# A change to a kernel

A Trainium2 kernel in Tile. Each change is traced through the code before it is run; then its result is given, and at the end why.

## The reference

~~~python
import math
import jax, jax.numpy as jnp
from jax import lax
import numpy as np
D_MODEL = 1024
BATCH = 1
SEQ = 256
DEPTH = 4
N_MIXERS = 3
EPS = 1e-6
D_FF = 2816
CONV_WIDTH = 3
MLA_HEADS = 16
Q_LORA = 256
KV_LORA = 128
QK_NOPE = 64
QK_ROPE = 32
QK_HEAD = QK_NOPE + QK_ROPE
V_HEAD = 64
ROPE_THETA = 10000.0
Q_BLOCK = 128
SG_WIDTH = D_MODEL
SG_GROUPS = 8
SG_CHUNK = 128
N_A = (DEPTH + 2) // 3
N_B = (DEPTH + 1) // 3
N_C = DEPTH // 3
kernel_name = "hybrid_interleaved_macaron_trunk"
def rms_norm(x, g):
    xf = x.astype(jnp.float32)
    y = xf * lax.rsqrt(jnp.mean(xf * xf, axis=-1, keepdims=True) + EPS)
    return y.astype(x.dtype) * g
def swiglu(x, w_gate, w_up, w_down):
    return (jax.nn.silu(x @ w_gate) * (x @ w_up)) @ w_down
def rope(t, cos, sin):
    t1, t2 = jnp.split(t, 2, axis=-1)
    return jnp.concatenate([t1 * cos - t2 * sin, t2 * cos + t1 * sin], axis=-1)
def short_conv_mixer(x, w_in, conv_k, w_out):
    d = x.shape[-1]
    proj = x @ w_in
    b_gate, c_gate, h = proj[..., :d], proj[..., d:2 * d], proj[..., 2 * d:]
    z = c_gate * h
    conv = lax.conv_general_dilated(
        z, conv_k[:, None, :].astype(z.dtype), window_strides=(1,),
        padding=[(CONV_WIDTH - 1, 0)], dimension_numbers=("NWC", "WIO", "NWC"),
        feature_group_count=d)
    return (b_gate * conv) @ w_out
def mla_mixer(x, cos, sin, w_a, q_norm, w_uq, kv_norm, w_ukv, q_gain, k_gain, w_o):
    bsz, s, _ = x.shape
    a = x @ w_a
    c_q = a[..., :Q_LORA]
    c_kv = a[..., Q_LORA:Q_LORA + KV_LORA]
    k_pe = a[..., Q_LORA + KV_LORA:]
    q = (rms_norm(c_q, q_norm) @ w_uq).reshape(bsz, s, MLA_HEADS, QK_HEAD)
    kv = (rms_norm(c_kv, kv_norm) @ w_ukv).reshape(bsz, s, MLA_HEADS, QK_NOPE + V_HEAD)
    k_nope, v = kv[..., :QK_NOPE], kv[..., QK_NOPE:]
    k = jnp.concatenate(
        [k_nope, jnp.broadcast_to(k_pe[:, :, None, :], (bsz, s, MLA_HEADS, QK_ROPE))], axis=-1)
    q = rms_norm(q, q_gain)
    k = rms_norm(k, k_gain)
    cos_h, sin_h = cos[:, :, None, :], sin[:, :, None, :]
    q = jnp.concatenate([q[..., :QK_NOPE], rope(q[..., QK_NOPE:], cos_h, sin_h)], axis=-1)
    k = jnp.concatenate([k[..., :QK_NOPE], rope(k[..., QK_NOPE:], cos_h, sin_h)], axis=-1)
    q = q.transpose(0, 2, 1, 3)
    k = k.transpose(0, 2, 1, 3)
    v = v.transpose(0, 2, 1, 3)
    scale = QK_HEAD ** -0.5
    outs = []
    for blk in range(s // Q_BLOCK):
        q0, end = blk * Q_BLOCK, (blk + 1) * Q_BLOCK
        qb = q[:, :, q0:end]
        kb, vb = k[:, :, :end], v[:, :, :end]
        sc = jnp.einsum("bhqd,bhkd->bhqk", qb, kb).astype(jnp.float32) * scale
        mask = jnp.arange(end)[None, :] <= jnp.arange(q0, end)[:, None]
        sc = jnp.where(mask[None, None], sc, -jnp.inf)
        p = jax.nn.softmax(sc, axis=-1).astype(vb.dtype)
        outs.append(jnp.einsum("bhqk,bhkd->bhqd", p, vb))
    o = jnp.concatenate(outs, axis=2)
    o = o.transpose(0, 2, 1, 3).reshape(bsz, s, MLA_HEADS * V_HEAD)
    return o @ w_o
def spatial_gating_mixer(x, w_in, v_norm, w_s, b_s, w_out):
    bsz, s, _ = x.shape
    z = jax.nn.gelu(x @ w_in)
    u, v = z[..., :SG_WIDTH], z[..., SG_WIDTH:]
    v = rms_norm(v, v_norm)
    cg = SG_WIDTH // SG_GROUPS
    v = v.reshape(bsz, s // SG_CHUNK, SG_CHUNK, SG_GROUPS, cg)
    causal = jnp.tril(jnp.ones((SG_CHUNK, SG_CHUNK), dtype=bool))
    w_masked = jnp.where(causal[None], w_s, jnp.zeros((), w_s.dtype))
    mixed = jnp.einsum("gts,bcsgk->bctgk", w_masked, v) + b_s.T[None, None, :, :, None]
    return (u * mixed.reshape(bsz, s, SG_WIDTH)) @ w_out
def setup_inputs(seed: int = 0) -> dict:
    key = jax.random.key(seed)
    ks = jax.random.split(key, 24)
    def nrm(k, shape, fan_in):
        return jax.random.normal(k, shape, jnp.float32) * fan_in ** -0.5
    def gain(k, shape):
        return 1.0 + 0.05 * jax.random.normal(k, shape, jnp.float32)
    x = jax.random.normal(ks[0], (BATCH, SEQ, D_MODEL), jnp.float32)
    start = jax.random.randint(ks[1], (BATCH,), 0, 4096, dtype=jnp.int32)
    positions = (start[:, None] + jnp.arange(SEQ, dtype=jnp.int32)[None, :]).astype(jnp.int32)
    return {
        "x": x,
        "positions": positions,
        "norm_g": gain(ks[2], (DEPTH, 3, D_MODEL)),
        "ffn_gate": nrm(ks[3], (DEPTH, 2, D_MODEL, D_FF), D_MODEL),
        "ffn_up": nrm(ks[4], (DEPTH, 2, D_MODEL, D_FF), D_MODEL),
        "ffn_down": nrm(ks[5], (DEPTH, 2, D_FF, D_MODEL), D_FF),
        "conv_w_in": nrm(ks[6], (N_A, D_MODEL, 3 * D_MODEL), D_MODEL),
        "conv_k": nrm(ks[7], (N_A, CONV_WIDTH, D_MODEL), CONV_WIDTH),
        "conv_w_out": nrm(ks[8], (N_A, D_MODEL, D_MODEL), D_MODEL),
        "mla_w_a": nrm(ks[9], (N_B, D_MODEL, Q_LORA + KV_LORA + QK_ROPE), D_MODEL),
        "mla_q_norm": gain(ks[10], (N_B, Q_LORA)),
        "mla_w_uq": nrm(ks[11], (N_B, Q_LORA, MLA_HEADS * QK_HEAD), Q_LORA),
        "mla_kv_norm": gain(ks[12], (N_B, KV_LORA)),
        "mla_w_ukv": nrm(ks[13], (N_B, KV_LORA, MLA_HEADS * (QK_NOPE + V_HEAD)), KV_LORA),
        "mla_q_gain": gain(ks[14], (N_B, QK_HEAD)),
        "mla_k_gain": gain(ks[15], (N_B, QK_HEAD)),
        "mla_w_o": nrm(ks[16], (N_B, MLA_HEADS * V_HEAD, D_MODEL), MLA_HEADS * V_HEAD),
        "sg_w_in": nrm(ks[17], (N_C, D_MODEL, 2 * SG_WIDTH), D_MODEL),
        "sg_v_norm": gain(ks[18], (N_C, SG_WIDTH)),
        "sg_w_s": nrm(ks[19], (N_C, SG_GROUPS, SG_CHUNK, SG_CHUNK), SG_CHUNK),
        "sg_b": 1.0 + 0.1 * jax.random.normal(ks[20], (N_C, SG_GROUPS, SG_CHUNK), jnp.float32),
        "sg_w_out": nrm(ks[21], (N_C, SG_WIDTH, D_MODEL), SG_WIDTH),
    }
def reference(x, positions, norm_g, ffn_gate, ffn_up, ffn_down,
              conv_w_in, conv_k, conv_w_out,
              mla_w_a, mla_q_norm, mla_w_uq, mla_kv_norm, mla_w_ukv, mla_q_gain, mla_k_gain, mla_w_o,
              sg_w_in, sg_v_norm, sg_w_s, sg_b, sg_w_out):
    inv_freq = 1.0 / (ROPE_THETA ** (jnp.arange(0, QK_ROPE, 2, dtype=jnp.float32) / QK_ROPE))
    ang = positions.astype(jnp.float32)[..., None] * inv_freq
    cos = jnp.cos(ang).astype(x.dtype)
    sin = jnp.sin(ang).astype(x.dtype)
    ia = ib = ic = 0
    for i in range(DEPTH):
        x = x + 0.5 * swiglu(rms_norm(x, norm_g[i, 0]), ffn_gate[i, 0], ffn_up[i, 0], ffn_down[i, 0])
        hn = rms_norm(x, norm_g[i, 1])
        kind = i % N_MIXERS
        if kind == 0:
            mix = short_conv_mixer(hn, conv_w_in[ia], conv_k[ia], conv_w_out[ia])
            ia += 1
        elif kind == 1:
            mix = mla_mixer(hn, cos, sin, mla_w_a[ib], mla_q_norm[ib], mla_w_uq[ib], mla_kv_norm[ib],
                            mla_w_ukv[ib], mla_q_gain[ib], mla_k_gain[ib], mla_w_o[ib])
            ib += 1
        else:
            mix = spatial_gating_mixer(hn, sg_w_in[ic], sg_v_norm[ic], sg_w_s[ic], sg_b[ic], sg_w_out[ic])
            ic += 1
        x = x + mix
        x = x + 0.5 * swiglu(rms_norm(x, norm_g[i, 2]), ffn_gate[i, 1], ffn_up[i, 1], ffn_down[i, 1])
    return x
_drawn_inputs = setup_inputs
def setup_inputs(seed=0):
    import zlib
    import numpy as np
    out = dict(_drawn_inputs(seed))
    spreads = {}
    factors = {'mla_q_norm': 6.496,
     'mla_kv_norm': 4.813,
     'mla_q_gain': 6.925,
     'mla_k_gain': 6.985,
     'sg_v_norm': 12.716,
     'sg_b': 4.614}
    for name, (base, spread) in spreads.items():
        noise = np.random.default_rng([zlib.crc32(name.encode()), seed]).standard_normal(out[name].shape)
        drawn = base * np.exp(spread * noise) if base else spread * noise
        out[name] = __import__('jax').numpy.asarray(drawn.astype(out[name].dtype))
    for name, factor in factors.items():
        out[name] = (out[name] * factor).astype(out[name].dtype)
    return out
~~~

## The kernel

This version passes the check below. Parts that the changes do not touch are left out, as marked.

~~~python
import math
from contextlib import ExitStack
import numpy as np
import concourse.bass as bass
import concourse.tile as tile
from concourse import bass_utils, mybir
from concourse._compat import with_exitstack
from concourse.masks import make_identity
F32 = mybir.dt.float32
F32R = mybir.dt.float32r
BF16 = mybir.dt.bfloat16
I32 = mybir.dt.int32
AF = mybir.ActivationFunctionType
ALU = mybir.AluOpType
AX = mybir.AxisListType
PSUM = bass.MemoryType.PSUM
P = 128
D = 1024
SEQ = 256
NT = SEQ // P
DFF = 2816
EPS = 1e-6
DEPTH = 4
HEADS = 16
QL, KVL = 256, 128
NOPE, ROPE, VH = 64, 32, 64
QH = NOPE + ROPE
GROUPS = 8
MASKED = -(2.0 ** 100)
UNIT = 1024
# ... lines 31 to 40 stand in the diff
        self.tc, self.nc = tc, tc.nc
        self.raw_pool, self.pool = raw_pool, pool
        self.plan = []
        self.made = []
    def add(self, w, c0, width, kts, per_unit):
# ... lines 46 to 53 stand in the diff
                self.plan.append((view if k == 0 else None, len(rows), k, n, width))
    def _make(self):
        nc = self.nc
        u = len(self.made)
        view, n_rows, k, n, width = self.plan[u]
# ... lines 59 to 61 left out
        src = self.raw[:, k : k + n, :]
        hi = self.pool.tile([P, n, width], F32R, tag="whi", name=f"whi{u}")
        lo = self.pool.tile([P, n, width], F32R, tag="wlo", name=f"wlo{u}")
# ... lines 65 to 67 left out
    def get(self, u):
        while len(self.made) < min(len(self.plan), u + AHEAD):
            self._make()
        return self.made[u]
@with_exitstack
def trunk(ctx: ExitStack, tc: tile.TileContext, x, positions, norm_g, ffn_gate, ffn_up, ffn_down,
          conv_w_in, conv_k, conv_w_out, mla_w_a, mla_q_norm, mla_w_uq, mla_kv_norm, mla_w_ukv,
          mla_q_gain, mla_k_gain, mla_w_o, sg_w_in, sg_v_norm, sg_w_s, sg_b, sg_w_out, out):
    nc = tc.nc
    const = ctx.enter_context(tc.tile_pool(name="const", bufs=1))
# ... lines 78 to 84 stand in the diff
    ids = [0]
    def slot(shape, dtype=F32):
        ids[0] += 1
        return slots.tile(shape, dtype, tag="s", name=f"s{ids[0]}")
    def acc():
        ids[0] += 1
        return ps_acc.tile([P, 512], F32, tag="acc", name=f"acc{ids[0]}")
    def trp():
        ids[0] += 1
        return ps_tr.tile([P, 4, P], F32, tag="tr", name=f"tr{ids[0]}")
    def tiny(n, tag="t1", bufs=8):
# ... lines 96 to 118 stand in the diff
    cursor = [0] * NT
    def unit(t):
        u = cursor[t]
        cursor[t] += 1
        return W.get(u)
# ... lines 124 to 131 left out
    def split(src, shape, g=None):
        hi, lo = slot(shape, F32R), slot(shape, F32R)
        nc.scalar.activation(hi, src, AF.Copy)
        nc.vector.tensor_tensor(out=lo, in0=src, in1=hi.bitcast(F32), op=ALU.subtract)
        return hi, lo
    def transposed(parts):
        tr = trp()
        for n, part in enumerate(parts):
            nc.tensor.transpose(tr[: part.shape[-1], n, :], part, ident)
        return tr
# ... lines 142 to 147 stand in the diff
        nc.tensor.matmul(ps, lhsT=ah[:, k, :], rhs=wl[:, wk, cols], start=False, stop=False)
        nc.tensor.matmul(ps, lhsT=al[:, k, :], rhs=wh[:, wk, cols], start=False, stop=last)
    def linear(t, a, width, n_kt):
        ps = acc()
        k = 0
        while k < n_kt:
            w = unit(t)
            for j in range(w[2]):
                mm3(ps[:, :width], a[(k + j) // 4], w, (k + j) % 4, j, slice(0, width), k + j == 0, k + j == n_kt - 1)
            k += w[2]
            yield
        return ps
    def linear_rows(t, a, n_kt):
        ps = [acc(), acc()]
        for k in range(n_kt):
            w = unit(t)
            ak = a(k)
            for h in range(2):
                mm3(ps[h], ak, w, k % 4, 0, slice(h * 512, (h + 1) * 512), k == 0, k == n_kt - 1)
            yield
        return ps
    def rsqrt_mean(ss, n, width=1, tag="rstd"):
        m = tiny(width, "ms")
        nc.gpsimd.tensor_scalar(m, ss, 1.0 / n, EPS, op0=ALU.mult, op1=ALU.add)
        r = tiny(width, tag)
        nc.gpsimd.tensor_tensor(out=r, in0=m, in1=neg_half[:, :width], op=ALU.pow)
        return r
    def normed(t, g):
# ... lines 176 to 185 stand in the diff
            r = rsqrt_mean(ss, D)
        return a, r
    def residual(t, ps, factor):
        with tc.high_priority(offset=CHAIN):
            for h in range(2):
                part = xs[t][:, h * 512 : (h + 1) * 512]
                if factor == 1.0:
                    nc.vector.tensor_tensor(out=part, in0=ps[h], in1=part, op=ALU.add)
                else:
                    nc.vector.scalar_tensor_tensor(out=part, in0=ps[h], scalar=factor, in1=part,
                                                   op0=ALU.mult, op1=ALU.add)
# ... lines 197 to 217 stand in the diff
        for j in range(2):
            c = yield from linear(t, a, 512, D // P)
            with tc.high_priority(offset=CHAIN):
                cs = slot([P, 512])
                nc.scalar.activation(cs, c, AF.Copy, scale=r)
            hp = yield from linear(t, a, 512, D // P)
            with tc.high_priority(offset=CHAIN):
# ... lines 225 to 227 left out
                zT = slot([P, 4, P + 2])
                if t == 0:
                    nc.vector.memset(zT[:, :, 0:2], 0.0)
                else:
                    nc.vector.tensor_copy(out=zT[:, :, 0:2], in_=shared["z", t - 1, j][:, :, P : P + 2])
                nc.scalar.activation(zT[:, :, 2 : P + 2], zp, AF.Copy)
                shared["z", t, j] = zT
# ... lines 235 to 244 stand in the diff
                bs = slot([P, 512])
                nc.scalar.activation(bs, b, AF.Copy, scale=r)
                bT = transposed([bs[:, k * P : (k + 1) * P] for k in range(4)])
                m = slot([P, 4, P])
                nc.vector.tensor_tensor(out=m, in0=bT, in1=cv, op=ALU.mult)
                ms.append(split(m, [P, 4, P]))
        ps = yield from linear_rows(t, lambda k: ms[k // 4], D // P)
        residual(t, ps, 1.0)
    def spatial(t, g, ic):
        a, r = normed(t, g)
        vs, sums = [], []
        for j in range(2):
            v = yield from linear(t, a, 512, D // P)
            with tc.high_priority(offset=CHAIN):
                vv = slot([P, 512])
                nc.scalar.activation(vv, v, AF.Gelu_apprx_tanh, scale=r)
                ss = tiny(1, "ss")
                junk = slots.tile([P, 512], BF16, tag="s", name=f"junk{ids[0]}")
                nc.scalar.activation(junk, vv, AF.Square, accum_out=ss)
                vs.append(vv)
                sums.append(ss)
        with tc.high_priority(offset=CHAIN):
            total = tiny(1, "ss2")
            nc.gpsimd.tensor_tensor(out=total, in0=sums[0], in1=sums[1], op=ALU.add)
            rv = rsqrt_mean(total, D, tag="rstd2")
# ... lines 270 to 276 stand in the diff
                    nc.tensor.matmul(mp[:, k * P : (k + 1) * P], lhsT=sg_wT[j][:, k, :], rhs=vn[:, k * P : (k + 1) * P],
                                     start=True, stop=True)
                mx = slot([P, 4, P])
                nc.vector.tensor_tensor(out=mx, in0=mp.rearrange("p (k n) -> p k n", n=P),
                                        in1=sg_bT[:, 4 * j : 4 * j + 4].unsqueeze(2).broadcast_to([P, 4, P]), op=ALU.add)
                mixed.append(mx)
        ms = []
        for j in range(2):
            u = yield from linear(t, a, 512, D // P)
            with tc.high_priority(offset=CHAIN):
                us = slot([P, 512])
                nc.scalar.activation(us, u, AF.Gelu_apprx_tanh, scale=r)
                m = slot([P, 512])
                nc.vector.tensor_tensor(out=m, in0=us, in1=mixed[j].rearrange("p k n -> p (k n)"), op=ALU.mult)
                ms.append(lhs_of(m, 4))
        ps = yield from linear_rows(t, lambda k: ms[k // 4], D // P)
# ... lines 293 to 301 stand in the diff
            nc.sync.dma_start(out=ws, in_=sg_w_s[ic, 4 * j : 4 * j + 4].rearrange("g t s -> t g s"))
            wm = slot([P, 4, P])
            nc.gpsimd.affine_select(out=wm, in_=ws, compare_op=ALU.is_ge, fill=0.0, base=0,
                                    pattern=[[0, 4], [-1, P]], channel_multiplier=1)
            tr = transposed([wm[:, k, :] for k in range(4)])
# ... lines 307 to 309 left out
    sg_v_gain = sg_wT = sg_bT = None
    def prepare_rope():
        H = ROPE // 2
# ... lines 313 to 316 left out
        pos_i = const.tile([P, NT], I32, tag="pos_i", name="pos_i")
        nc.gpsimd.dma_start(out=pos_i, in_=positions[0].rearrange("(t p) -> p t", p=P), allow_slow_non_contiguous=True)
        pos = const.tile([P, NT], F32, tag="pos", name="pos")
        nc.vector.tensor_copy(out=pos, in_=pos_i)
# ... lines 321 to 327 stand in the diff
        MAGIC = 1.5 * 2.0 ** 23
        def rounded(src, scale):
            y = t_()
            nc.vector.tensor_scalar(y, src, scale, MAGIC, op0=ALU.mult, op1=ALU.add)
# ... lines 332 to 353 left out
        for n, scale in ((nA, 2 ** 20), (nB, 2 ** 9)):
# ... lines 355 to 385 left out
            nc.vector.tensor_scalar(z, y, LIM, -LIM, op0=ALU.min, op1=ALU.max)
            return z
        sin = const.tile([P, NT, H], F32, tag="sin", name="sin")
        cos = const.tile([P, NT, H], F32, tag="cos", name="cos")
# ... lines 390 to 547 stand in the diff
            for part in (1, 2, 0):
                W.add(conv_w_in[ia], part * D + j * 512, 512, range(D // P), 2)
        W.add(conv_w_out[ia], 0, D, range(D // P), 1)
    def plan_spatial(ic):
# ... lines 552 to 556 left out
    for i in range(DEPTH):
# ... lines 558 to 560 left out
        counts[kind] += 1
        blocks.append(("ffn", i, 1))
    for kind, i, j in blocks:
        {"ffn": lambda: plan_ffn(i, j), "conv": lambda: plan_conv(j), "mla": lambda: plan_mla(j),
# ... lines 565 to 608 stand in the diff
        "mla_w_a", "mla_q_norm", "mla_w_uq", "mla_kv_norm", "mla_w_ukv", "mla_q_gain", "mla_k_gain", "mla_w_o",
        "sg_w_in", "sg_v_norm", "sg_w_s", "sg_b", "sg_w_out"]
_OUT = (1, SEQ, D)
def kernel(**inputs):
    import concourse.bacc as _bacc
    nc = _bacc.Bacc("TRN2", target_bir_lowering=False, num_devices=1)
    arrays, args = {}, []
    for name in _INS:
        a = np.ascontiguousarray(inputs[name])
# ... lines 618 to 624 stand in the diff
~~~

## The check

Each version is built for the chip and then run in the instruction-level simulator with its race detector on. The run must end, and the outputs must be finite and agree with the reference within bounds. A version can fail by a data race, a semaphore race, a deadlock, NaN or inf, wrong values, a read of memory that it has not written, or a refusal by the build. The simulator fills memory that was never written with NaN and refuses most reads of bytes that still belong to an earlier tile. Tile gives a tile its slot at its first write; tiles of one tag take their slots in the order in which the code first writes them, while other ready work may be reordered; a deadlock over slots is found when the kernel is built.

## Change 1, to the kernel above

~~~diff
--- before.py
+++ after.py
@@ -31,10 +31,17 @@
 RAW = 2 * UNIT
 N_UNITS = 9
 N_RAW = 3
-N_SLOTS = 34
+N_SLOTS = 35
 AHEAD = 8
 LAG = 4
 CHAIN = 400
+SMALL = 4
+N_DRAM = 4
+N_BIG = 4
+DEEP = 2
+FIRST_LAG = 1
+RAMP = 16
+TURN = lambda nc: nc.sync
 FF_CHUNKS = [(c, min(512, DFF - c)) for c in range(0, DFF, 512)]
 class Weights:
     def __init__(self, tc, raw_pool, pool):
@@ -46,8 +53,10 @@
         v = w.rearrange("(kt p) n -> p kt n", p=P)
         per_raw = max(per_unit, (RAW // (per_unit * width)) * per_unit)
         kts = list(kts)
-        for r in range(0, len(kts), per_raw):
-            rows = kts[r : r + per_raw]
+        r = 0
+        while r < len(kts):
+            rows = kts[r : r + (per_unit if len(self.plan) < SMALL else per_raw)]
+            r += len(rows)
             view = v[:, rows[0] : rows[-1] + 1, c0 : c0 + width]
             for k in range(0, len(rows), per_unit):
                 n = min(per_unit, len(rows) - k)
@@ -78,7 +87,9 @@
     raw_pool = ctx.enter_context(tc.tile_pool(name="raw", bufs=N_RAW))
     w_pool = ctx.enter_context(tc.tile_pool(name="w", bufs=N_UNITS))
     slots = ctx.enter_context(tc.tile_pool(name="slots", bufs=N_SLOTS))
-    gains = ctx.enter_context(tc.tile_pool(name="gains", bufs=2))
+    gains = ctx.enter_context(tc.tile_pool(name="gains", bufs=1))
+    bigs = ctx.enter_context(tc.tile_pool(name="bigs", bufs=N_BIG))
+    dram = ctx.enter_context(tc.tile_pool(name="dram", bufs=N_DRAM, space=bass.MemoryType.DRAM))
     small = ctx.enter_context(tc.tile_pool(name="small", bufs=8))
     ps_acc = ctx.enter_context(tc.tile_pool(name="ps_acc", bufs=6, space=PSUM))
     ps_tr = ctx.enter_context(tc.tile_pool(name="ps_tr", bufs=2, space=PSUM))
@@ -96,23 +107,49 @@
         ids[0] += 1
         return small.tile([P, n], F32, tag=tag, name=f"{tag}_{ids[0]}", bufs=bufs)
     xs = [const.tile([P, D], F32, tag=f"x{t}", name=f"x{t}") for t in range(NT)]
-    for t in range(NT):
-        nc.scalar.dma_start(out=xs[t], in_=x[0, t * P : (t + 1) * P, :])
+    nc.sync.dma_start(out=xs[0], in_=x[0, :P, :])
     ident = const.tile([P, P], F32, tag="ident", name="ident")
     make_identity(nc, ident)
+    NK = D // P
+    n_rows = [DEPTH * 3 * NK, 2 * 3 * NK + GROUPS + QL // P + KVL // P + 2]
+    rows = [slot([P, P]) for _ in range(2)]
+    nc.scalar.dma_start(out=rows[0][: n_rows[0]], in_=norm_g.rearrange("i j (k p) -> (i j k) p", p=P))
+    nc.gpsimd.memset(rows[1], 0.0)
+    at = 0
+    for src in (conv_k.rearrange("a w (k p) -> (a w k) p", p=P), sg_b[0], mla_q_norm.rearrange("o (k p) -> (o k) p", p=P),
+                mla_kv_norm, mla_q_gain, mla_k_gain):
+        nc.gpsimd.dma_start(out=rows[1][at : at + src.shape[0], : src.shape[1]], in_=src)
+        at += src.shape[0]
+    columns = []
+    def make_columns(n):
+        tr = ps_tr.tile([P, 4, P], F32, tag="tr", name=f"columns_tr{n}")
+        nc.tensor.transpose(tr[:, 0, : n_rows[n]], rows[n][: n_rows[n]], ident[: n_rows[n], : n_rows[n]])
+        y = const.tile([P, n_rows[n]], F32, tag=f"columns{n}", name=f"columns{n}")
+        nc.vector.tensor_copy(out=y, in_=tr[:, 0, : n_rows[n]])
+        columns.append(y)
+    make_columns(0)
+    def norm_gain(i, which):
+        at = (i * 3 + which) * NK
+        return columns[0][:, at : at + NK]
+    def column(at, n):
+        return columns[1][:, at : at + n]
+    C_CONV, C_SGB, C_QN, C_KVN, C_QG, C_KG = 0, 48, 56, 58, 59, 60
+    def later_constants():
+        nonlocal causal_r, ident_r
+        make_columns(1)
+        causal = slot([P, P])
+        nc.gpsimd.memset(causal, 0.0)
+        nc.gpsimd.affine_select(out=causal, in_=causal, compare_op=ALU.is_ge, fill=MASKED, base=0,
+                                pattern=[[-1, P]], channel_multiplier=1)
+        causal_r = const.tile([P, P], F32R, tag="causal_r", name="causal_r")
+        nc.vector.tensor_copy(out=causal_r, in_=causal)
+        ident_r = const.tile([P, P], F32R, tag="ident_r", name="ident_r")
+        nc.vector.tensor_copy(out=ident_r, in_=ident)
+    causal_r = ident_r = None
     neg_half = const.tile([P, HEADS], F32, tag="neg_half", name="neg_half")
     nc.gpsimd.memset(neg_half, -0.5)
-    causal = const.tile([P, SEQ], F32, tag="causal", name="causal")
-    nc.gpsimd.memset(causal, 0.0)
-    nc.gpsimd.affine_select(out=causal, in_=causal, compare_op=ALU.is_ge, fill=MASKED, base=SEQ - P,
-                            pattern=[[-1, SEQ]], channel_multiplier=1)
-    causal_r = const.tile([P, SEQ], F32R, tag="causal_r", name="causal_r")
-    nc.vector.tensor_copy(out=causal_r, in_=causal)
-    ident_r = const.tile([P, P], F32R, tag="ident_r", name="ident_r")
-    nc.vector.tensor_copy(out=ident_r, in_=ident)
-    def gain_row(src, n, tag="gain", bufs=2):
-        ids[0] += 1
-        g = gains.tile([P, n], F32, tag=tag, name=f"{tag}_{ids[0]}", bufs=bufs)
+    def gain_row(src, n, tag="gain"):
+        g = gains.tile([P, n], F32, tag=tag, name=f"{tag}_row")
         nc.gpsimd.dma_start(out=g, in_=src.partition_broadcast(P))
         return g
     W = Weights(tc, raw_pool, w_pool)
@@ -142,6 +179,26 @@
     def lhs_of(src, n):
         tr = transposed([src[:, k * P : (k + 1) * P] for k in range(n)])
         return split(tr[:, :n, :], [P, n, P])
+    def big(shape):
+        ids[0] += 1
+        return bigs.tile(shape, F32, tag="big", name=f"big{ids[0]}")
+    def turned(z, n):
+        ids[0] += 1
+        d = dram.tile([4, 32, 4, n, 32], F32, tag="turn", name=f"turn{ids[0]}")
+        y = big([P, 4, n, 32])
+        TURN(nc).dma_start(out=d.rearrange("i a j k b -> (i a) j k b"), in_=z)
+        for j in range(4):
+            TURN(nc).dma_start(out=y[32 * j : 32 * j + 32], in_=d[:, :, j].rearrange("i a k b -> a i k b"))
+        parts = []
+        for k in range(0, n, 4):
+            m = min(4, n - k)
+            hi, lo = slot([P, m, P], F32R), slot([P, m, P], F32R)
+            src = y[:, :, k : k + m].rearrange("p i k b -> p k i b")
+            nc.scalar.activation(hi.rearrange("p k (i b) -> p k i b", b=32), src, AF.Copy)
+            nc.vector.tensor_tensor(out=lo.rearrange("p k (i b) -> p k i b", b=32), in0=src,
+                                    in1=hi.bitcast(F32).rearrange("p k (i b) -> p k i b", b=32), op=ALU.subtract)
+            parts.append((hi, lo))
+        return parts
     def mm3(ps, a, w, k, wk, cols, first, last):
         (ah, al), (wh, wl, _) = a, w
         nc.tensor.matmul(ps, lhsT=ah[:, k, :], rhs=wh[:, wk, cols], start=first, stop=False)
@@ -176,10 +233,11 @@
         a = []
         with tc.high_priority(offset=CHAIN):
             for h in range(2):
-                xg = slot([P, 512])
-                nc.vector.tensor_tensor(out=xg, in0=xs[t][:, h * 512 : (h + 1) * 512],
-                                        in1=g[:, h * 512 : (h + 1) * 512], op=ALU.mult)
-                a.append(lhs_of(xg, 4))
+                tr = transposed([xs[t][:, (4 * h + k) * P : (4 * h + k + 1) * P] for k in range(4)])
+                xg = slot([P, 4, P])
+                nc.vector.tensor_tensor(out=xg, in0=tr, in1=g[:, 4 * h : 4 * h + 4].unsqueeze(2).broadcast_to([P, 4, P]),
+                                        op=ALU.mult)
+                a.append(split(xg, [P, 4, P]))
             ss = tiny(1, "ss")
             junk = slots.tile([P, D], BF16, tag="s", name=f"junk{ids[0]}")
             nc.scalar.activation(junk, xs[t], AF.Square, accum_out=ss)
@@ -197,21 +255,26 @@
     def ffn(t, g):
         a, r = normed(t, g)
         hs = []
-        for c, w in FF_CHUNKS:
-            gate = yield from linear(t, a, w, D // P)
+        for n, (c, w) in enumerate(FF_CHUNKS):
+            gate = yield from linear(t, a, w, NK)
             with tc.high_priority(offset=CHAIN):
                 sg = slot([P, w])
                 nc.scalar.activation(sg, gate[:, :w], AF.Silu, scale=r)
-            up = yield from linear(t, a, w, D // P)
+            up = yield from linear(t, a, w, NK)
+            if n % 2 == 0:
+                k0 = 0
+                nk = (w + (FF_CHUNKS[n + 1][1] if n + 1 < len(FF_CHUNKS) else 0)) // P
+                z = big([P, 4, nk, 32])
             with tc.high_priority(offset=CHAIN):
                 h = slot([P, w])
                 nc.vector.scalar_tensor_tensor(out=h, in0=up[:, :w], scalar=r, in1=sg, op0=ALU.mult, op1=ALU.mult)
-                hs.append(lhs_of(h, w // P))
+                nc.vector.transpose(z[:, :, k0 : k0 + w // P].rearrange("p j k b -> p k j b"),
+                                    h.rearrange("p (k j b) -> p k j b", j=4, b=32))
+            k0 += w // P
+            if k0 == nk:
+                hs += turned(z, nk)
         ps = yield from linear_rows(t, lambda k: hs[k // 4], DFF // P)
         residual(t, ps, 0.5)
-    conv_kT = const.tile([P, 2, 3, D // P], F32, tag="conv_kT", name="conv_kT")
-    nc.gpsimd.dma_start(out=conv_kT, in_=conv_k.rearrange("a w (kt p) -> p a w kt", p=P),
-                        allow_slow_non_contiguous=True)
     def conv(t, g, ia, shared):
         a, r = normed(t, g)
         ms = []
@@ -235,10 +298,10 @@
                 cv = slot([P, 4, P])
                 for k in range(4):
                     d = 4 * j + k
-                    nc.vector.tensor_scalar(cv[:, k, :], zT[:, k, 0:P], conv_kT[:, ia, 0, d : d + 1], None, op0=ALU.mult)
+                    nc.vector.tensor_scalar(cv[:, k, :], zT[:, k, 0:P], column(C_CONV + (3 * ia) * NK + d, 1), None, op0=ALU.mult)
                     for w in (1, 2):
                         nc.vector.scalar_tensor_tensor(out=cv[:, k, :], in0=zT[:, k, w : w + P],
-                                                       scalar=conv_kT[:, ia, w, d : d + 1], in1=cv[:, k, :],
+                                                       scalar=column(C_CONV + (3 * ia + w) * NK + d, 1), in1=cv[:, k, :],
                                                        op0=ALU.mult, op1=ALU.add)
             b = yield from linear(t, a, 512, D // P)
             with tc.high_priority(offset=CHAIN):
@@ -270,7 +333,7 @@
             mixed = []
             for j in range(2):
                 vn = slot([P, 512])
-                nc.vector.scalar_tensor_tensor(out=vn, in0=vs[j], scalar=rv, in1=sg_v_gain[:, j * 512 : (j + 1) * 512],
+                nc.vector.scalar_tensor_tensor(out=vn, in0=vs[j], scalar=rv, in1=sg_v_gain[j],
                                                op0=ALU.mult, op1=ALU.mult)
                 mp = acc()
                 for k in range(4):
@@ -293,9 +356,10 @@
         residual(t, ps, 1.0)
     def prepare_spatial(ic):
         nonlocal sg_v_gain, sg_wT, sg_bT
-        sg_v_gain = gain_row(sg_v_norm[ic], D, "sg_gain", 1)
-        sg_bT = const.tile([P, GROUPS], F32, tag="sg_bT", name="sg_bT")
-        nc.gpsimd.dma_start(out=sg_bT, in_=sg_b[ic].rearrange("g t -> t g"), allow_slow_non_contiguous=True)
+        sg_v_gain = [slot([P, 512]) for _ in range(2)]
+        for j in range(2):
+            nc.gpsimd.dma_start(out=sg_v_gain[j], in_=sg_v_norm[ic, 512 * j : 512 * j + 512].partition_broadcast(P))
+        sg_bT = column(C_SGB, GROUPS)
         sg_wT = []
         for j in range(2):
             ws = slot([P, 4, P])
@@ -321,7 +385,7 @@
         n_el = NT * H
         def t_():
             ids[0] += 1
-            return small.tile([P, n_el], F32, tag="rope", name=f"rope{ids[0]}", bufs=16)
+            return small.tile([P, n_el], F32, tag="rope", name=f"rope{ids[0]}", bufs=12)
         ang = t_()
         for t in range(NT):
             nc.vector.tensor_scalar(ang[:, t * H : (t + 1) * H], inv_freq, pos[:, t : t + 1], None, op0=ALU.mult)
@@ -390,158 +454,185 @@
         nc.scalar.activation(sin.rearrange("p t h -> p (t h)"), wrapped(th, 0.0), AF.Sin)
         nc.scalar.activation(cos.rearrange("p t h -> p (t h)"), wrapped(th, math.pi / 2), AF.Sin)
         return cos, sin
+    def prepare_mla(ib):
+        cos, sin = prepare_rope()
+        H = ROPE // 2
+        gain = const.tile([P, 1], F32, tag="qk_gain", name="qk_gain")
+        nc.vector.tensor_tensor(out=gain, in0=column(C_QG + ib, 1), in1=column(C_KG + ib, 1), op=ALU.mult)
+        nc.vector.memset(gain[NOPE:QH], 1.0)
+        tables = {}
+        for name, src in (("q", mla_q_gain), ("k", mla_k_gain)):
+            pe = gain_row(src[ib, NOPE:], ROPE, name + "_pe")
+            cc = const.tile([P, NT, ROPE], F32, tag=name + "_cc", name=name + "_cc")
+            ss = const.tile([P, NT, ROPE], F32, tag=name + "_ss", name=name + "_ss")
+            for t in range(NT):
+                halves = (slice(0, H), slice(H, ROPE))
+                for h in range(2):
+                    nc.vector.tensor_tensor(out=cc[:, t, halves[h]], in0=cos[:, t, :], in1=pe[:, halves[h]], op=ALU.mult)
+                    nc.vector.tensor_tensor(out=ss[:, t, halves[h]], in0=sin[:, t, :], in1=pe[:, halves[1 - h]], op=ALU.mult)
+                nc.vector.tensor_scalar(ss[:, t, :H], ss[:, t, :H], -1.0, None, op0=ALU.mult)
+            tables[name] = (cc, ss)
+        return {"gain": gain, "tables": tables, "ib": ib}
+    def rope_into(dst, src, table, t, n):
+        H = ROPE // 2
+        cc, ss = table
+        eng = nc.vector
+        ids[0] += 1
+        u = small.tile([P, n, ROPE], F32, tag=f"ro{n}", name=f"ro{ids[0]}", bufs=3)
+        eng.tensor_tensor(out=u[:, :, :H], in0=src[:, :, H:], in1=ss[:, t, :H].unsqueeze(1).broadcast_to([P, n, H]), op=ALU.mult)
+        eng.tensor_tensor(out=u[:, :, H:], in0=src[:, :, :H], in1=ss[:, t, H:].unsqueeze(1).broadcast_to([P, n, H]), op=ALU.mult)
+        eng.tensor_tensor(out=dst, in0=src, in1=cc[:, t, :].unsqueeze(1).broadcast_to([P, n, ROPE]), op=ALU.mult)
+        eng.tensor_tensor(out=dst, in0=dst, in1=u, op=ALU.add)
+    def power(src, bias, scale, width, tag, bufs=8):
+        m = tiny(width, "ms")
+        nc.gpsimd.tensor_scalar(m, src, scale, bias, op0=ALU.mult, op1=ALU.add)
+        r = tiny(width, tag, bufs)
+        nc.gpsimd.tensor_tensor(out=r, in0=m, in1=neg_half[:, :width], op=ALU.pow)
+        return r
     def mla(t, g, ib, shared):
-        cos, sin, qn_g, kvn_g, qg_b, kg_b = (shared[n] for n in ("cos", "sin", "q_norm", "kv_norm", "q_gain", "k_gain"))
-        H = ROPE // 2
+        tables = shared["tables"]
+        qk_gain = shared["gain"]
         a, r = normed(t, g)
-        ps = yield from linear(t, a, QL + KVL + ROPE, D // P)
+        ps = yield from linear(t, a, QL + KVL + ROPE, NK)
         with tc.high_priority(offset=CHAIN):
             av = slot([P, QL + KVL + ROPE])
             nc.scalar.activation(av, ps[:, : QL + KVL + ROPE], AF.Copy, scale=r)
-            cn = slot([P, QL + KVL])
-            nc.vector.tensor_tensor(out=cn[:, :QL], in0=av[:, :QL], in1=qn_g, op=ALU.mult)
-            nc.vector.tensor_tensor(out=cn[:, QL:], in0=av[:, QL : QL + KVL], in1=kvn_g, op=ALU.mult)
-            c = lhs_of(cn, 3)
+            tr = transposed([av[:, k * P : (k + 1) * P] for k in (2, 0, 1)])
+            cg = slot([P, 3, P])
+            nc.vector.tensor_tensor(out=cg[:, :1], in0=tr[:, :1], op=ALU.mult,
+                                    in1=column(C_KVN + ib, 1).unsqueeze(2).broadcast_to([P, 1, P]))
+            nc.vector.tensor_tensor(out=cg[:, 1:], in0=tr[:, 1:3], op=ALU.mult,
+                                    in1=column(C_QN + 2 * ib, 2).unsqueeze(2).broadcast_to([P, 2, P]))
+            c = split(cg, [P, 3, P])
             junk = slots.tile([P, QL], BF16, tag="s", name=f"junk{ids[0]}")
             ssq, sskv, sspe = tiny(1, "ss"), tiny(1, "ss"), tiny(1, "sspe")
+            nc.scalar.activation(junk[:, :KVL], av[:, QL : QL + KVL], AF.Square, accum_out=sskv)
+            rkv = power(sskv, EPS, 1.0 / KVL, 1, "rkv")
+            nc.scalar.activation(junk[:, :ROPE], av[:, QL + KVL :], AF.Square, accum_out=sspe)
             nc.scalar.activation(junk, av[:, :QL], AF.Square, accum_out=ssq)
-            nc.scalar.activation(junk[:, :KVL], av[:, QL : QL + KVL], AF.Square, accum_out=sskv)
-            nc.scalar.activation(junk[:, :ROPE], av[:, QL + KVL :], AF.Square, accum_out=sspe)
-            rq = rsqrt_mean(ssq, QL, tag="rq")
-            rkv = rsqrt_mean(sskv, KVL, tag="rkv")
-            kp = tiny(ROPE, "kp")
-            nc.vector.tensor_tensor(out=kp, in0=av[:, QL + KVL :], in1=kg_b[:, NOPE:], op=ALU.mult)
-            kr = tiny(ROPE, "kr")
-            rope_into(kr.unsqueeze(1), kp.unsqueeze(1), cos, sin, t, 1)
-        yield "end"
-        q_parts = []
+            rq = power(ssq, EPS, 1.0 / QL, 1, "rq")
+            base = tiny(1, "base")
+            nc.gpsimd.tensor_scalar(base, sspe, 1.0 / QH, EPS, op0=ALU.mult, op1=ALU.add)
+            kr = tiny(ROPE, "kr", 2)
+            rope_into(kr.unsqueeze(1), av[:, QL + KVL :].unsqueeze(1), tables["k"], t, 1)
+        kv_parts, kT = [], []
+        for b in range(4):
+            ps = acc()
+            if b % 2 == 0:
+                w = unit(t)
+            mm3(ps, c, w, 0, 0, slice(512 * (b % 2), 512 * (b % 2) + 512), True, True)
+            with tc.high_priority(offset=CHAIN):
+                kv = slot([P, 4, NOPE + VH])
+                nc.scalar.activation(kv, ps.rearrange("p (h d) -> p h d", d=NOPE + VH), AF.Copy, scale=rkv)
+                sq = slot([P, 4, NOPE])
+                nc.gpsimd.tensor_tensor(out=sq, in0=kv[:, :, :NOPE], in1=kv[:, :, :NOPE], op=ALU.mult)
+                ss = tiny(4, "ssk")
+                nc.vector.tensor_reduce(out=ss, in_=sq, axis=AX.X, op=ALU.add)
+                m = tiny(4, "msk")
+                nc.vector.tensor_scalar(m, ss, 1.0 / QH, base, op0=ALU.mult, op1=ALU.add)
+                rk = tiny(4, "rk")
+                nc.gpsimd.tensor_tensor(out=rk, in0=m, in1=neg_half[:, :4], op=ALU.pow)
+                kn = slot([P, 4, QH])
+                nc.vector.tensor_tensor(out=kn[:, :, :NOPE], in0=kv[:, :, :NOPE],
+                                        in1=rk.unsqueeze(2).broadcast_to([P, 4, NOPE]), op=ALU.mult)
+                nc.vector.tensor_tensor(out=kn[:, :, NOPE:], in0=kr.unsqueeze(1).broadcast_to([P, 4, ROPE]),
+                                        in1=rk.unsqueeze(2).broadcast_to([P, 4, ROPE]), op=ALU.mult)
+                tr = transposed([kn[:, k, :] for k in range(4)])
+                y = slot([QH, 4, P])
+                nc.scalar.activation(y, tr[:QH], AF.Copy)
+                kT.append(y)
+            kv_parts.append(kv)
+            yield
+        shared["v", t] = kv_parts
+        shared["kT", t] = kT
+        qT = []
+        fs = tiny(HEADS, "fs")
         ss_q = tiny(HEADS, "ssh")
         for b in range(4):
             ps = acc()
+            w = unit(t)
             for k in range(2):
-                w = unit_of_columns(t, k, b)
-                mm3(ps[:, :384], c, w, k, 0, slice(384 * (b % 2), 384 * (b % 2) + 384), k == 0, k == 1)
+                mm3(ps[:, :384], c, w, 1 + k, k, slice(0, 384), k == 0, k == 1, )
             with tc.high_priority(offset=CHAIN):
                 q = slot([P, 4, QH])
                 nc.scalar.activation(q, ps[:, :384].rearrange("p (h d) -> p h d", d=QH), AF.Copy, scale=rq)
+                qr = slot([P, 4, ROPE])
+                rope_into(qr, q[:, :, NOPE:], tables["q"], t, 4)
                 sq = slot([P, 4, QH])
-                nc.scalar.activation(sq, q, AF.Square)
+                nc.gpsimd.tensor_tensor(out=sq, in0=q, in1=q, op=ALU.mult)
+                nc.vector.tensor_copy(out=q[:, :, NOPE:], in_=qr)
+                tr = transposed([q[:, k, :] for k in range(4)])
+                y = slot([QH, 4, P])
+                nc.scalar.activation(y, tr[:QH], AF.Copy, scale=qk_gain[:QH])
+                qT.append(y)
                 nc.vector.tensor_reduce(out=ss_q[:, 4 * b : 4 * b + 4], in_=sq, axis=AX.X, op=ALU.add)
-            q_parts.append(q)
+                m = tiny(4, "msk")
+                nc.vector.tensor_scalar(m, ss_q[:, 4 * b : 4 * b + 4], QH * EPS, None, op0=ALU.add)
+                nc.gpsimd.tensor_tensor(out=fs[:, 4 * b : 4 * b + 4], in0=m, in1=neg_half[:, :4], op=ALU.pow)
             yield
-        kv_parts = []
-        ss_k = tiny(HEADS, "ssh")
-        for b in range(4):
-            ps = acc()
-            w = unit_of_columns2(t, b)
-            mm3(ps, c, w, 2, 0, slice(512 * (b % 2), 512 * (b % 2) + 512), True, True)
-            with tc.high_priority(offset=CHAIN):
-                kv = slot([P, 4, NOPE + VH])
-                nc.scalar.activation(kv, ps.rearrange("p (h d) -> p h d", d=NOPE + VH), AF.Copy, scale=rkv)
-                sq = slot([P, 4, NOPE])
-                nc.scalar.activation(sq, kv[:, :, :NOPE], AF.Square)
-                nc.vector.tensor_reduce(out=ss_k[:, 4 * b : 4 * b + 4], in_=sq, axis=AX.X, op=ALU.add)
-            kv_parts.append(kv)
-            yield
-        shared["v", t] = kv_parts
-        with tc.high_priority(offset=CHAIN):
-            nc.vector.tensor_scalar(ss_k, ss_k, sspe, None, op0=ALU.add)
-            r_q = rsqrt_mean(ss_q, QH, HEADS, "rstdh")
-            r_k = rsqrt_mean(ss_k, QH, HEADS, "rstdh")
-            qT, kT = [], []
-            for b in range(4):
-                hb = slice(4 * b, 4 * b + 4)
-                kn = slot([P, 4, QH])
-                nc.vector.tensor_tensor(out=kn[:, :, :NOPE], in0=kv_parts[b][:, :, :NOPE],
-                                        in1=r_k[:, hb].unsqueeze(2).broadcast_to([P, 4, NOPE]), op=ALU.mult)
-                nc.vector.tensor_tensor(out=kn[:, :, :NOPE], in0=kn[:, :, :NOPE],
-                                        in1=kg_b[:, :NOPE].unsqueeze(1).broadcast_to([P, 4, NOPE]), op=ALU.mult)
-                nc.vector.tensor_tensor(out=kn[:, :, NOPE:], in0=kr.unsqueeze(1).broadcast_to([P, 4, ROPE]),
-                                        in1=r_k[:, hb].unsqueeze(2).broadcast_to([P, 4, ROPE]), op=ALU.mult)
-                qn = slot([P, 4, QH])
-                nc.vector.tensor_tensor(out=qn, in0=q_parts[b], in1=r_q[:, hb].unsqueeze(2).broadcast_to([P, 4, QH]), op=ALU.mult)
-                nc.vector.tensor_tensor(out=qn, in0=qn, in1=qg_b.unsqueeze(1).broadcast_to([P, 4, QH]), op=ALU.mult)
-                qr = slot([P, 4, ROPE])
-                rope_into(qr, qn[:, :, NOPE:], cos, sin, t, 4)
-                nc.vector.tensor_copy(out=qn[:, :, NOPE:], in_=qr)
-                for src, dst in ((kn, kT), (qn, qT)):
-                    tr = transposed([src[:, k, :] for k in range(4)])
-                    y = slot([QH, 4, P])
-                    nc.scalar.activation(y, tr[:QH], AF.Copy)
-                    dst.append(y)
-        shared["kT", t] = kT
-        yield "end"
         n_kb = t + 1
-        per = 4 // n_kb if n_kb < 3 else 1
+        per = 4 // n_kb
         os_ = []
         sums = tiny(HEADS, "psum")
-        for b8 in range(2):
-            ops = acc()
-            for h0 in range(8 * b8, 8 * b8 + 8, per):
-                with tc.high_priority(offset=CHAIN):
-                    sc = acc()
-                    scv = sc.rearrange("p (h k n) -> p h k n", h=per, k=n_kb)
-                    mask = causal_r[:, SEQ - n_kb * P :].unsqueeze(1).broadcast_to([P, per, n_kb * P])
-                    nc.tensor.matmul(sc, lhsT=ident_r, rhs=mask, start=True, stop=True, skip_group_check=True)
-                    for i in range(per):
-                        h = h0 + i
-                        for kb in range(n_kb):
-                            nc.tensor.matmul(scv[:, i, kb, :], lhsT=qT[h // 4][:, h % 4, :], rhs=shared["kT", kb][h // 4][:, h % 4, :],
-                                             start=False, stop=True, skip_group_check=True)
-                    mx = tiny(per, "mx")
-                    nc.vector.tensor_reduce(out=mx, in_=sc.rearrange("p (h n) -> p h n", h=per), axis=AX.X, op=ALU.max)
-                    nb = tiny(per, "nb")
-                    nc.vector.tensor_scalar(nb, mx, -(QH ** -0.5), None, op0=ALU.mult)
-                    p = slot([P, per, n_kb, P])
-                    for i in range(per):
-                        nc.scalar.activation(p[:, i], scv[:, i], AF.Exp, bias=nb[:, i : i + 1], scale=QH ** -0.5,
-                                             accum_out=sums[:, h0 + i : h0 + i + 1])
-                    tr = transposed([p[:, i, kb, :] for i in range(per) for kb in range(n_kb)])
-                    pT = slot([P, 4, P])
-                    nc.scalar.activation(pT, tr, AF.Copy)
-                    for i in range(per):
-                        h = h0 + i
-                        for kb in range(n_kb):
-                            nc.tensor.matmul(ops[:, (h % 8) * VH : (h % 8 + 1) * VH], lhsT=pT[:, i * n_kb + kb, :],
-                                             rhs=shared["v", kb][h // 4][:, h % 4, NOPE:], start=(kb == 0), stop=(kb == n_kb - 1))
-                yield
-            with tc.high_priority(offset=CHAIN):
+        banks = {}
+        def scores(h0):
+            sc = acc()
+            scv = sc.rearrange("p (h k n) -> p h k n", h=per, k=n_kb)
+            nc.tensor.matmul(scv[:, :, n_kb - 1, :], lhsT=ident_r, rhs=causal_r.unsqueeze(1).broadcast_to([P, per, P]),
+                             start=True, stop=True, skip_group_check=True)
+            for i in range(per):
+                h = h0 + i
+                for kb in range(n_kb):
+                    nc.tensor.matmul(scv[:, i, kb, :], lhsT=qT[h // 4][:, h % 4, :], rhs=shared["kT", kb][h // 4][:, h % 4, :],
+                                     start=False, stop=True, skip_group_check=True)
+            mx = tiny(per, "mx")
+            nc.vector.tensor_reduce(out=mx, in_=sc.rearrange("p (h n) -> p h n", h=per), axis=AX.X, op=ALU.max)
+            nb = tiny(per, "nb")
+            nc.vector.scalar_tensor_tensor(out=nb, in0=mx, scalar=-1.0, in1=fs[:, h0 : h0 + per], op0=ALU.mult, op1=ALU.mult)
+            p = slot([P, per, n_kb, P])
+            for i in range(per):
+                nc.scalar.activation(p[:, i], scv[:, i], AF.Exp, bias=nb[:, i : i + 1], scale=fs[:, h0 + i : h0 + i + 1],
+                                     accum_out=sums[:, h0 + i : h0 + i + 1])
+            return p
+        def values(h0, p):
+            b8 = h0 // 8
+            if h0 % 8 == 0:
+                banks[b8] = acc()
+            ops = banks[b8]
+            tr = transposed([p[:, i, kb, :] for i in range(per) for kb in range(n_kb)])
+            pT = slot([P, 4, P])
+            nc.vector.tensor_copy(out=pT, in_=tr)
+            for i in range(per):
+                h = h0 + i
+                for kb in range(n_kb):
+                    nc.tensor.matmul(ops[:, (h % 8) * VH : (h % 8 + 1) * VH], lhsT=pT[:, i * n_kb + kb, :],
+                                     rhs=shared["v", kb][h // 4][:, h % 4, NOPE:], start=(kb == 0), stop=(kb == n_kb - 1))
+            if h0 % 8 + per == 8:
                 rs = tiny(8, "rs")
                 nc.vector.reciprocal(out=rs, in_=sums[:, 8 * b8 : 8 * b8 + 8])
                 o = slot([P, 8, VH])
                 nc.vector.tensor_tensor(out=o, in0=ops.rearrange("p (h d) -> p h d", d=VH),
                                         in1=rs.unsqueeze(2).broadcast_to([P, 8, VH]), op=ALU.mult)
                 os_.append(lhs_of(o.rearrange("p h d -> p (h d)"), 4))
-        ps = yield from linear_rows(t, lambda k: os_[k // 4], D // P)
+        pending = []
+        for h0 in range(0, HEADS, per):
+            with tc.high_priority(offset=CHAIN):
+                pending.append((h0, scores(h0)))
+                if len(pending) > DEEP:
+                    values(*pending.pop(0))
+            yield
+        with tc.high_priority(offset=CHAIN):
+            while pending:
+                values(*pending.pop(0))
+        yield
+        ps = yield from linear_rows(t, lambda k: os_[k // 4], NK)
         residual(t, ps, 1.0)
-    held = [{} for _ in range(NT)]
-    def unit_of_columns(t, k, b):
-        if b % 2 == 0:
-            held[t][k] = unit(t)
-        return held[t][k]
-    def unit_of_columns2(t, b):
-        if b % 2 == 0:
-            held[t][0] = unit(t)
-        return held[t][0]
-    def rope_into(dst, src, cos, sin, t, n):
-        H = ROPE // 2
-        cb = cos[:, t, :].unsqueeze(1).broadcast_to([P, n, H])
-        sb = sin[:, t, :].unsqueeze(1).broadcast_to([P, n, H])
-        u1, u2 = tiny(n * H, f"ro{n}"), tiny(n * H, f"ro{n}")
-        v1, v2 = (u.rearrange("p (n h) -> p n h", n=n) for u in (u1, u2))
-        t1, t2 = src[:, :, :H], src[:, :, H:]
-        nc.vector.tensor_tensor(out=v1, in0=t2, in1=sb, op=ALU.mult)
-        nc.vector.tensor_tensor(out=v2, in0=t1, in1=sb, op=ALU.mult)
-        nc.vector.tensor_tensor(out=dst[:, :, :H], in0=t1, in1=cb, op=ALU.mult)
-        nc.vector.tensor_tensor(out=dst[:, :, :H], in0=dst[:, :, :H], in1=v1, op=ALU.subtract)
-        nc.vector.tensor_tensor(out=dst[:, :, H:], in0=t2, in1=cb, op=ALU.mult)
-        nc.vector.tensor_tensor(out=dst[:, :, H:], in0=dst[:, :, H:], in1=v2, op=ALU.add)
     def plan_mla(ib):
         W.add(mla_w_a[ib], 0, QL + KVL + ROPE, range(D // P), 2)
         for half in range(2):
-            W.add(mla_w_uq[ib], 768 * half, 768, range(2), 1)
-        for half in range(2):
             W.add(mla_w_ukv[ib], 1024 * half, 1024, range(1), 1)
+        for b in range(4):
+            W.add(mla_w_uq[ib], 384 * b, 384, range(2), 2)
         W.add(mla_w_o[ib], 0, D, range(D // P), 1)
     def plan_conv(ia):
         for j in range(2):
@@ -565,44 +656,32 @@
          "spatial": lambda: plan_spatial(j)}[kind]()
     def advance(stream):
         return next(stream, "end")
-    slot_of_norm = {"ffn": None}
-    prepared = {}
+    W.get(0)
+    for t in range(1, NT):
+        nc.scalar.dma_start(out=xs[t], in_=x[0, t * P : (t + 1) * P, :])
     for n, (kind, i, j) in enumerate(blocks):
+        if n == 1:
+            later_constants()
         which = 1 if kind != "ffn" else (0 if j == 0 else 2)
-        g = gain_row(norm_g[i, which], D)
+        g = norm_gain(i, which)
         shared = {}
         if kind == "mla":
-            if "cos" not in prepared:
-                prepared["cos"], prepared["sin"] = prepare_rope()
-            shared.update(prepared)
-            shared["q_norm"] = gain_row(mla_q_norm[j], QL, "q_norm", 1)
-            shared["kv_norm"] = gain_row(mla_kv_norm[j], KVL, "kv_norm", 1)
-            shared["q_gain"] = gain_row(mla_q_gain[j], QH, "q_gain", 1)
-            shared["k_gain"] = gain_row(mla_k_gain[j], QH, "k_gain", 1)
+            shared.update(prepare_mla(j))
         if kind == "spatial":
             prepare_spatial(j)
         make = {"ffn": lambda t: ffn(t, g), "conv": lambda t: conv(t, g, j, shared),
                 "mla": lambda t: mla(t, g, j, shared), "spatial": lambda t: spatial(t, g, j)}[kind]
         streams = [make(t) for t in range(NT)]
-        phase = True
         done = [False] * NT
-        def step(t):
-            y = next(streams[t], StopIteration)
-            if y is StopIteration:
-                done[t] = True
-                return "end"
-            return y
-        while not done[0]:
-            ended = False
-            for _ in range(LAG):
-                if step(0) == "end":
-                    ended = True
-                    break
-            while not ended:
-                step(1)
-                ended = step(0) == "end"
-            while not done[1] and step(1) != "end":
-                pass
+        steps = [0] * NT
+        while not all(done):
+            lag = FIRST_LAG if n == 0 and steps[0] < RAMP else LAG
+            if not done[0]:
+                done[0] = next(streams[0], "end") == "end"
+                steps[0] += 1
+            if (steps[0] - steps[1] >= lag or done[0]) and not done[1]:
+                done[1] = next(streams[1], "end") == "end"
+                steps[1] += 1
     for t in range(NT):
         nc.sync.dma_start(out=out[0, t * P : (t + 1) * P, :], in_=xs[t])
 _INS = ["x", "positions", "norm_g", "ffn_gate", "ffn_up", "ffn_down", "conv_w_in", "conv_k", "conv_w_out",
@@ -618,7 +697,7 @@
         arrays[f"in_{name}_dram"] = a
         args.append(nc.dram_tensor(f"in_{name}_dram", a.shape, mybir.dt.from_np(a.dtype), kind="ExternalInput").ap())
     args.append(nc.dram_tensor("out_dram", _OUT, F32, kind="ExternalOutput").ap())
-    with tile.TileContext(nc, schedule_with_timeline_sim=True) as tc:
+    with tile.TileContext(nc) as tc:
         trunk(tc, *args)
     r = bass_utils.run_bass_kernel_spmd(nc, [arrays], core_ids=[0])
     return r.results[0]["out_dram"]
~~~

### Trace

**Step 1. The diff, hunk by hunk.**
- Constants: `N_SLOTS` becomes 35; `SMALL`, `N_DRAM`, `N_BIG`, `DEEP`, `FIRST_LAG`, `RAMP` and `TURN` are new.
- `Weights.add`: the first units get one raw tile each.
- Pools: `gains` has one buffer; `bigs` (4) and a DRAM pool (4) are new.
- Setup: gains arrive as rows in two "s" slots and are PE-transposed into `columns0` and `columns1`; the mask shrinks to [P, P].
- `turned`: the h transpose becomes DVE 32x32 blocks, DRAM tile "turn", tile y, then split.
- `normed`: transposes x, then multiplies by a gain column.
- `ffn`: pairs of chunks share one z.
- `conv` and `spatial`: columns replace `conv_kT` and `sg_bT`; the v gain sits in two slots.
- Rope: 16 buffers become 12.
- MLA: rewritten tables, unit order, q scale folded into Exp, mask on one key block, delayed `values`.
- - Driver: a step lag replaces the "end" phases; the timeline argument goes.

**Step 2. Raw loads.** With `len(self.plan) < SMALL`, `rows` has `per_unit` entries, so one plan entry with a view is appended, and `r += len(rows)` advances. Later groups use `per_raw`. Every group's k == 0 entry has a view, so `self.raw` is refreshed.

**Step 3. Column indices.** `rows[0]` gets 4*3*8 = 96 rows, and exactly 96 are transposed. `rows[1]` gets conv 0-47, sg_b 48-55, q norm 56-57, kv norm 58, q gain 59, k gain 60: 61 in all, agreeing with `n_rows[1]` = 48+8+2+1+2 and with the `C_` constants. The two gain rows are 96 wide; `nc.gpsimd.memset(rows[1], 0.0)` fills the rest. `columns[1]` is first read by conv in block 1, and `later_constants()` runs at n == 1 before it. `causal_r` is bound there too, ahead of MLA.

**Step 4. The FFN turn.** Does each element reach its place? Block transposition gives z[32i+f, j, k, a] = h[32i+a, 128k+32j+f]. The first DMA makes d[i, f, j, k, a]; the second puts d[:, :, j] as "a i k b" at y[32j+f, i, k, a]. Thus partition 32j+f is the feature within k-tile k, and `"p i k b -> p k i b"` gives token 32i+a. This is the lhsT layout.

Pairs: chunks 0 and 1 give nk = 8, chunks 2 and 3 give 8, the last pair 4+2 = 6. The parts hold 4,4,4,4,4,2 tiles, so `hs[k // 4]` at k = 21 is part 5, index 1. z is fully written before the DMA, as `k0 == nk` gates it. Each DMA pair on d is a write followed by reads of a pool tile, which Tile tracks. The Trainium skill says two DMAs on one queue are not ordered by the queue, so that semaphore is what closes it. Engine operands have at most four dims and partition starts are at 0.

**Step 5. bigs order.** First writes: t0 z, t1 z, t0 y, t1 y, then t0 z again. The fifth needs the first z, released by its own DMA, which waits on nothing later. Four buffers suffice.

**Step 6. normed.** `tr` is [P, 4, P] in PSUM, one PSUM input with an SBUF column broadcast. Gain index 4h+k matches x's columns (4h+k)*P. This equals transposing x*g.

**Step 7. MLA weights and algebra.** Plan: 4 units of w_a, 2 of ukv, 4 of uq with n = 2, 8 of w_o. Consumption: linear 4; `unit(t)` at b = 0 and 2; one per q block with wk = k; then 8. They agree. `transposed` orders (2, 0, 1), so c index 0 is kv and 1 + k is q.

q factor: (ss/96+EPS)^-0.5 * 96^-0.5 = (ss+96*EPS)^-0.5, which is `fs`; it is positive, so `nb` = -max*fs is right. Key: base = sspe/96+EPS with sspe taken before gain, as in the reference. Rope: ss[:H] = -sin*g2 and ss[H:] = sin*g1, giving t1g1cos - t2g2sin and t2g2cos + t1g1sin. The nope product gain is put on qT's partitions; partitions 64-95 are 1.0, since the tables already carry those gains. `sq` reads q before `tensor_copy` replaces the rope part, a tracked WAR.

**Step 8. The narrow mask, t = 1.** per = 2, n_kb = 2. The mask matmul has start=True on key block 1 only. Does key block 0 add to stale data? The Trainium skill's PSUM page states that the first matmul clears bits over the whole 2 KiB bank of the written quadrants and that a later one without the flag overwrites where clear. `sc` is a whole bank, M is 128, so block 0 is overwritten and block 1 adds to the mask. Both are TensorE, and matmuls complete in program order. The mask's operands are ready long before qT, and it is the tile's first write. For t = 0 the mask covers all 512 columns. -2^100*fs is finite and Exp gives 0; the diagonal always survives.

**Step 9. Slots.** FFN: t0 hs 12, t1 a 4 + hs 8 + sg + h, plus `rows[1]` in block 0: 27. When t1's last part is made its a is dead: about 24 plus a temporary. MLA, t0 in its second attention step and t1 in its second q step: t0 kv 4, kT 4, qT about 3, p 2; t1 kv 4, kT 4, qT 2, c 2, q, qr, sq: 28. Later, t0 kv, kT and os 12 with t1 kv 4, kT 4, qT 4, p 3, pT: 28. Below 35.

**Step 10. Banks and units.** acc: t0's `linear_rows` holds 2, t1 one `ops` and some sc: within 6. t1's attention takes 9 steps, t0's 5, so t0 uses all 8 w_o units before t1 begins; 8 held against 9 buffers, and t1's attention needs no unit.

**Step 11. Driver.** A step difference of 4 means t0's `shared["z", 0, j]` and kT exist before t1 reads them, also in trace order. Generators yield None; exhaustion gives "end".

**Step 12. Space in bytes.** raw 24576, w 73728, slots 35*2080 = 72800, bigs 16384: 187488. Visible constants about 11870, gains 256, small about 9100: near 208700 against about 212,800. The previous version by the same sum is near 206800, so growth is about 1.9 KB and some 4 KB remains. Unseen tiles sit in both versions. The 12 rope buffers depend on lines left out (332 to 385); no count can be formed there.

**Step 13. Forecast.** No printed line leads to a failure. The riskiest new access is key block 0's accumulation on unmasked columns, closed by `start=True` on the same bank. What remains open is the reduced rope buffers, the tight space and the builder's treatment of the blocked `nc.vector.transpose`. A pass is expected.

Verdict before the run: it passes the check (chance of passing: 80 in 100).

### Result

The version passed the check.

## Why change 1 passed

A near version gave wrong values:

~~~text
output 0 (1, 256, 1024): relative error 5.564e-01 (under 2e-2 is asked for); farthest at (0, 193, 81): -9.190052032470703 for 21.88897705078125
~~~

From that version to this one:

~~~diff
--- before.py
+++ after.py
@@ -585,5 +585,5 @@
                 for kb in range(n_kb):
                     nc.tensor.matmul(scv[:, i, kb, :], lhsT=qT[h // 4][:, h % 4, :], rhs=shared["kT", kb][h // 4][:, h % 4, :],
-                                     start=(kb < n_kb - 1), stop=True, skip_group_check=True)
+                                     start=False, stop=True, skip_group_check=True)
             mx = tiny(per, "mx")
             nc.vector.tensor_reduce(out=mx, in_=sc.rearrange("p (h n) -> p h n", h=per), axis=AX.X, op=ALU.max)
~~~

The riskiest place is `scores` for t = 1, where per = 2 and n_kb = 2. The mask matmul writes only `scv[:, :, n_kb - 1, :]`, key block 1 of each head, with `start=True`. The PSUM page of the Trainium skill gives the deciding rule: such a matmul clears the written-bits of the whole 2 KiB bank in the quadrants it writes. Later matmuls without the flag overwrite where a bit is clear and add where it is set. So key block 0 is overwritten although the mask never wrote it, and key block 1 adds to the mask. The line that keeps this right is `start=False, stop=True, skip_group_check=True` on every score matmul.

The near version had `start=(kb < n_kb - 1)`. For t = 1 the kb = 0 matmul of each head then cleared the bank's bits again, so the kb = 1 matmul overwrote the mask instead of adding to it, and the causal mask was lost in the diagonal block. For t = 0, n_kb is 1 and the expression is false, so the mask stays. The message agrees: relative error 5.564e-01, farthest at row 193, which lies in the second tile (rows 128 to 255). The values were finite, as an overwritten mask leaves ordinary scores.

On a chip. No chip run of this version is shown, and a pass in the simulator leaves that open.

The trace in hindsight. The forecast was right, and step 8 decided it: it names the bank-wide clearing, the overwrite in block 0 and the add onto the mask in block 1. Two closures are narrower than they look. Step 9 counts slots for FFN and MLA, not for conv or for spatial, where `sg_v_gain` now takes two slots. Step 10 counts 8 held units against 9 buffers without the units that `AHEAD` makes beyond them. Step 5's order depends on step counts in the left-out `plan_ffn`, and step 12's total on left-out tiles. For this build and simulator run the result settles the doubts of step 13: the 12 rope buffers, the space and the blocked `nc.vector.transpose`. It also settles the slot and unit counts.

To carry over. When a mask or seed matmul is narrowed to part of a PSUM bank, check that it alone carries `start=True` and that every later matmul in that bank's group carries `start=False`, since a second start clears the bits over the whole bank in the quadrants written.
